# Filler matmuls on TensorE around the routing wait before the expert loop

A Trainium2 kernel in raw Bass, reviewed for correctness before it was run.

## The reference

~~~python
import jax, jax.numpy as jnp
from jax import lax
import numpy as np
D_MODEL = 1024
BATCH = 1
SEQ = 256
DEPTH = 2
N_MIXERS = 2
N_A_LAYERS = (DEPTH + 1) // 2
N_B_LAYERS = DEPTH // 2
RMS_EPS = 1e-6
RWKV_HEAD = 64
RWKV_HEADS = D_MODEL // RWKV_HEAD
LORA_DECAY = 64
LORA_AAA = 64
LORA_GATE = 160
RWKV_GN_EPS = 64e-5
N_SHIFT = 6
RET_HEADS = 4
RET_QK = D_MODEL // RET_HEADS
RET_V = 2 * RET_QK
RET_CHUNK = 128
ROPE_BASE = 10000.0
D_FF = 2816
N_EXPERTS = 8
TOP_K = 2
D_FF_EXPERT = 3584
kernel_name = "hybrid_rwkv7_retnet_moe"
def rmsnorm(x, g):
    xf = x.astype(jnp.float32)
    y = xf * lax.rsqrt(jnp.mean(xf * xf, axis=-1, keepdims=True) + RMS_EPS)
    return (y * g.astype(jnp.float32)).astype(x.dtype)
def token_shift(x):
    return jnp.pad(x, ((0, 0), (1, 0), (0, 0)))[:, :-1]
def rwkv7_time_mix(h, mu, wr, wk, wv, wo, w0, w1, w2, a0, a1, a2, g1, g2,
                   k_k, k_a, r_k, gn_w, gn_b):
    B, T, D = h.shape
    H, N = RWKV_HEADS, RWKV_HEAD
    f32 = jnp.float32
    dx = token_shift(h) - h
    xr = h + dx * mu[0]
    xw = h + dx * mu[1]
    xk = h + dx * mu[2]
    xv = h + dx * mu[3]
    xa = h + dx * mu[4]
    xg = h + dx * mu[5]
    r = xr @ wr
    k = xk @ wk
    v = xv @ wv
    w = -jax.nn.softplus(-(w0 + jnp.tanh(xw @ w1) @ w2)) - 0.5
    a = jax.nn.sigmoid(a0 + (xa @ a1) @ a2)
    g = jax.nn.sigmoid(xg @ g1) @ g2
    kk = (k * k_k).reshape(B, T, H, N).astype(f32)
    kk = kk / jnp.maximum(jnp.sqrt(jnp.sum(kk * kk, axis=-1, keepdims=True)), 1e-12)
    k = k * (1.0 + (a - 1.0) * k_a)
    def heads_tm(t):
        return t.astype(f32).reshape(B, T, H, N).transpose(1, 0, 2, 3)
    decay = jnp.exp(-jnp.exp(w.astype(f32)))
    a_h = heads_tm(a)
    kk_t = kk.transpose(1, 0, 2, 3)
    xs = (heads_tm(r), heads_tm(decay), heads_tm(k), heads_tm(v), -kk_t, kk_t * a_h)
    def step(S, inp):
        r_t, d_t, k_t, v_t, aa_t, bb_t = inp
        sa = jnp.einsum('bhvk,bhk->bhv', S, aa_t)
        S = S * d_t[:, :, None, :] + sa[..., :, None] * bb_t[..., None, :] \
            + v_t[..., :, None] * k_t[..., None, :]
        y = jnp.einsum('bhvk,bhk->bhv', S, r_t)
        return S, y
    S0 = jnp.zeros((B, H, N, N), f32)
    _, y = lax.scan(step, S0, xs)
    y = y.transpose(1, 0, 2, 3)
    mean = jnp.mean(y, axis=-1, keepdims=True)
    var = jnp.mean(jnp.square(y - mean), axis=-1, keepdims=True)
    y = ((y - mean) * lax.rsqrt(var + RWKV_GN_EPS)).reshape(B, T, D)
    y = y * gn_w.astype(f32) + gn_b.astype(f32)
    rh = r.astype(f32).reshape(B, T, H, N)
    kh = k.astype(f32).reshape(B, T, H, N)
    vh = v.astype(f32).reshape(B, T, H, N)
    bonus = jnp.sum(rh * kh * r_k.astype(f32), axis=-1, keepdims=True) * vh
    y = y + bonus.reshape(B, T, D)
    return ((y.astype(h.dtype) * g) @ wo).astype(h.dtype)
def rotate_every_two(t):
    t1 = t[..., ::2]
    t2 = t[..., 1::2]
    return jnp.stack((-t2, t1), axis=-1).reshape(t.shape)
def retention_rotation(t):
    T = t.shape[1]
    angle = 1.0 / (ROPE_BASE ** jnp.linspace(0.0, 1.0, RET_QK // 2, dtype=jnp.float32))
    angle = jnp.repeat(angle, 2)
    pos = jnp.arange(T, dtype=jnp.float32)
    ang = pos[:, None] * angle[None, :]
    sin = jnp.sin(ang)[None, :, None, :]
    cos = jnp.cos(ang)[None, :, None, :]
    return t * cos + rotate_every_two(t) * sin
def retention_mix(h, wq, wk, wv, wg, wo):
    B, T, D = h.shape
    H, dk, dv, C = RET_HEADS, RET_QK, RET_V, RET_CHUNK
    NC = T // C
    f32 = jnp.float32
    q = (h @ wq).astype(f32).reshape(B, T, H, dk)
    k = (h @ wk).astype(f32).reshape(B, T, H, dk) * (dk ** -0.5)
    v = (h @ wv).astype(f32).reshape(B, T, H, dv)
    g = h @ wg
    q = retention_rotation(q)
    k = retention_rotation(k)
    lg = jnp.log(1.0 - 2.0 ** (-5.0 - jnp.arange(H, dtype=f32)))
    n = jnp.arange(C, dtype=f32)
    diff = n[:, None] - n[None, :]
    intra = jnp.where(diff >= 0, jnp.exp(lg[:, None, None] * jnp.maximum(diff, 0.0)), 0.0)
    q_decay = jnp.exp(lg[:, None] * (n[None, :] + 1.0))
    k_decay = jnp.exp(lg[:, None] * (C - 1.0 - n[None, :]))
    chunk_decay = jnp.exp(lg * C)
    def chunks(t):
        return t.reshape(B, NC, C, H, t.shape[-1]).transpose(1, 0, 3, 2, 4)
    def step(R, inp):
        qc, kc, vc = inp
        s = jnp.einsum('bhcd,bhmd->bhcm', qc, kc) * intra[None]
        o = jnp.einsum('bhcm,bhme->bhce', s, vc) \
            + jnp.einsum('bhcd,bhde->bhce', qc, R) * q_decay[None, :, :, None]
        R = R * chunk_decay[None, :, None, None] \
            + jnp.einsum('bhmd,bhme->bhde', kc * k_decay[None, :, :, None], vc)
        return R, o
    R0 = jnp.zeros((B, H, dk, dv), f32)
    _, o = lax.scan(step, R0, (chunks(q), chunks(k), chunks(v)))
    o = o.transpose(1, 0, 3, 2, 4).reshape(B, T, H, dv)
    o = o * lax.rsqrt(jnp.mean(o * o, axis=-1, keepdims=True) + RMS_EPS)
    o = o.reshape(B, T, H * dv).astype(h.dtype)
    return ((jax.nn.silu(g) * o) @ wo).astype(h.dtype)
def swiglu(x, w1, w3, w2):
    return (jax.nn.silu(x @ w1) * (x @ w3)) @ w2
def moe_swiglu(h, router, w1, w3, w2):
    B, T, D = h.shape
    xt = h.reshape(B * T, D)
    logits = (xt @ router).astype(jnp.float32)
    top_val, top_idx = lax.top_k(logits, TOP_K)
    gates = jax.nn.softmax(top_val, axis=-1)
    combine = jnp.sum(jax.nn.one_hot(top_idx, N_EXPERTS, dtype=jnp.float32) * gates[..., None], axis=1)
    out = jnp.zeros((B * T, D), jnp.float32)
    for e in range(N_EXPERTS):
        out = out + combine[:, e:e + 1] * swiglu(xt, w1[e], w3[e], w2[e]).astype(jnp.float32)
    return out.astype(h.dtype).reshape(B, T, D)
def setup_inputs(seed: int = 0) -> dict:
    key = jax.random.key(seed)
    ks = iter(jax.random.split(key, 48))
    D = D_MODEL
    NA, NB = N_A_LAYERS, N_B_LAYERS
    H, N = RWKV_HEADS, RWKV_HEAD
    def nrm(shape, scale):
        return jax.random.normal(next(ks), shape, jnp.float32) * scale
    def uni(shape, lo, hi):
        return jax.random.uniform(next(ks), shape, jnp.float32, lo, hi)
    inp = {}
    inp["x"] = nrm((BATCH, SEQ, D), 1.0)
    inp["norm_mix"] = 1.0 + nrm((DEPTH, D), 0.02)
    inp["norm_ffn"] = 1.0 + nrm((DEPTH, D), 0.02)
    inp["norm_final"] = 1.0 + nrm((D,), 0.02)
    inp["a_mu"] = uni((NA, N_SHIFT, D), 0.0, 1.0)
    inp["a_wr"] = nrm((NA, D, D), D ** -0.5)
    inp["a_wk"] = nrm((NA, D, D), D ** -0.5)
    inp["a_wv"] = nrm((NA, D, D), D ** -0.5)
    inp["a_wo"] = nrm((NA, D, D), D ** -0.5)
    inp["a_w0"] = uni((NA, D), -6.0, 1.0)
    inp["a_w1"] = nrm((NA, D, LORA_DECAY), D ** -0.5)
    inp["a_w2"] = nrm((NA, LORA_DECAY, D), 0.1 * LORA_DECAY ** -0.5)
    inp["a_a0"] = nrm((NA, D), 0.1)
    inp["a_a1"] = nrm((NA, D, LORA_AAA), D ** -0.5)
    inp["a_a2"] = nrm((NA, LORA_AAA, D), 0.1 * LORA_AAA ** -0.5)
    inp["a_g1"] = nrm((NA, D, LORA_GATE), D ** -0.5)
    inp["a_g2"] = nrm((NA, LORA_GATE, D), LORA_GATE ** -0.5)
    inp["a_kk"] = 0.85 + nrm((NA, D), 0.05)
    inp["a_ka"] = 1.0 + nrm((NA, D), 0.05)
    inp["a_rk"] = nrm((NA, H, N), 0.1)
    inp["a_gn_w"] = 1.0 + nrm((NA, D), 0.02)
    inp["a_gn_b"] = nrm((NA, D), 0.02)
    inp["b_wq"] = nrm((NB, D, RET_HEADS * RET_QK), D ** -0.5)
    inp["b_wk"] = nrm((NB, D, RET_HEADS * RET_QK), D ** -0.5)
    inp["b_wv"] = nrm((NB, D, RET_HEADS * RET_V), D ** -0.5)
    inp["b_wg"] = nrm((NB, D, RET_HEADS * RET_V), D ** -0.5)
    inp["b_wo"] = nrm((NB, RET_HEADS * RET_V, D), (RET_HEADS * RET_V) ** -0.5)
    inp["f_w1"] = nrm((NA, D, D_FF), D ** -0.5)
    inp["f_w3"] = nrm((NA, D, D_FF), D ** -0.5)
    inp["f_w2"] = nrm((NA, D_FF, D), D_FF ** -0.5)
    inp["m_router"] = nrm((NB, D, N_EXPERTS), D ** -0.5)
    inp["m_w1"] = nrm((NB, N_EXPERTS, D, D_FF_EXPERT), D ** -0.5)
    inp["m_w3"] = nrm((NB, N_EXPERTS, D, D_FF_EXPERT), D ** -0.5)
    inp["m_w2"] = nrm((NB, N_EXPERTS, D_FF_EXPERT, D), D_FF_EXPERT ** -0.5)
    return inp
def reference(x, norm_mix, norm_ffn, norm_final,
              a_mu, a_wr, a_wk, a_wv, a_wo, a_w0, a_w1, a_w2, a_a0, a_a1, a_a2,
              a_g1, a_g2, a_kk, a_ka, a_rk, a_gn_w, a_gn_b,
              b_wq, b_wk, b_wv, b_wg, b_wo,
              f_w1, f_w3, f_w2,
              m_router, m_w1, m_w3, m_w2):
    h = x
    for i in range(DEPTH):
        j = i // N_MIXERS
        u = rmsnorm(h, norm_mix[i])
        if i % N_MIXERS == 0:
            h = h + rwkv7_time_mix(u, a_mu[j], a_wr[j], a_wk[j], a_wv[j], a_wo[j],
                                   a_w0[j], a_w1[j], a_w2[j], a_a0[j], a_a1[j], a_a2[j],
                                   a_g1[j], a_g2[j], a_kk[j], a_ka[j], a_rk[j],
                                   a_gn_w[j], a_gn_b[j])
        else:
            h = h + retention_mix(u, b_wq[j], b_wk[j], b_wv[j], b_wg[j], b_wo[j])
        u = rmsnorm(h, norm_ffn[i])
        c = i // 2
        if i % 2 == 0:
            h = h + swiglu(u, f_w1[c], f_w3[c], f_w2[c]).astype(h.dtype)
        else:
            h = h + moe_swiglu(u, m_router[c], m_w1[c], m_w3[c], m_w2[c])
    return rmsnorm(h, norm_final)
_drawn_inputs = setup_inputs
def setup_inputs(seed=0):
    import zlib
    import numpy as np
    out = dict(_drawn_inputs(seed))
    spreads = {}
    factors = {'norm_final': 2.992, 'a_w1': 4.64, 'a_w2': 4.962}
    for name, (base, spread) in spreads.items():
        noise = np.random.default_rng([zlib.crc32(name.encode()), seed]).standard_normal(out[name].shape)
        drawn = base * np.exp(spread * noise) if base else spread * noise
        out[name] = __import__('jax').numpy.asarray(drawn.astype(out[name].dtype))
    for name, factor in factors.items():
        out[name] = (out[name] * factor).astype(out[name].dtype)
    return out
~~~

## The kernel before

This version passed the check below.

Parts that the change does not touch are left out, as marked.

~~~python
import math
from contextlib import ExitStack
import numpy as np
import concourse.bass as bass
from concourse import mybir
F32 = mybir.dt.float32
F32R = mybir.dt.float32r
I32 = mybir.dt.int32
ALU = mybir.AluOpType
ACT = mybir.ActivationFunctionType
AX = mybir.AxisListType
P = 128
D = 1024
T = 256
KT = D // P
TT = T // P
EPS = 1e-6
GN_EPS = 64e-5
NH, HN = 16, 64
NP = NH // 2
CH = 64
NC = T // CH
LEVELS = 6
FF = 2816
FT = FF // P
RH, RK, RV = 4, 256, 512
NE = 8
FE = 3584
FJ = FE // 512
SLOT = 4096
R_SLOTS = 10
UNIT = 2048
RING = 6
PAIRS, M_PAIRS = 3, 6
U_W2 = FT
U_Q = U_W2 + FT // 2
U_K = U_Q + RH
U_V = U_K + RH
U_G = U_V + 8
U_O = U_G + 8
PRE = U_O + 8
E_UNITS = 6 * FJ
FIRST = 4
EXTRA = 3
AHEAD = 4
NI = NE + EXTRA
assert E_UNITS % RING == 0 and E_UNITS % M_PAIRS == 0
C_ID, C_ONE, C_TRI, C_IOTA, C_TIE, C_EIDX = 0, 128, 256, 384, 512, 576
C_COLS = 592
(V_NM0, V_NF0, V_NM1, V_NF1, V_MU, V_W0, V_A0, V_KK, V_KA, V_RK) = (0, 1, 2, 3, 4, 10, 11, 12, 13, 14)
P_ROUTER = 15 * KT
P_COLS = P_ROUTER + KT * NE
Q_BO, Q_MASK, Q_SEL, Q_MU, Q_EYE, Q_LOW0, Q_UP0, Q_LEV = 0, 128, 256, 258, 322, 386, 450, 514
Q_COLS = Q_LEV + (LEVELS - 1) * 64
# ... lines 55 to 94 left out
def build(nc, x, consts, qconsts, tabs, params, rows, rstream, pstream, mstream, out):
    ctx = ExitStack()
    with ctx:
        def sb(name, cols, dt=F32):
            return ctx.enter_context(nc.sbuf_tensor(name, [P, cols], dt))
        def sem(name):
            return ctx.enter_context(nc.semaphore(name))
        PAIR_COLS, WORK = PAIRS * 2 * UNIT, 25088
        with nc.sbuf_tensor("mem", [P, RING * UNIT + PAIR_COLS + WORK], F32) as mem:
# ... lines 104 to 106 left out
        with nc.sbuf_tensor("work", [P, WORK], F32) as work:
# ... lines 108 to 115 left out
        sent = nc.dram_tensor("sent", ((NI + 1) * P, D), F32, kind="Internal").ap()
        back = nc.dram_tensor("back", ((NI + 1) * P, D), F32, kind="Internal").ap()
        ps = ctx.enter_context(nc.psum_tensor("ps", [P, 8, 512], F32))
        def slot(p):
            return mem[:, p * SLOT:(p + 1) * SLOT]
        def unit(i):
            p = (i + FIRST) % RING
            return ring[:, p * UNIT:(p + 1) * UNIT]
        def pair(i):
            n = i % (M_PAIRS if i >= PRE else PAIRS)
            base, at = (pairs_r, n * 2 * UNIT) if n < PAIRS else (workr, 12288 + (n - PAIRS) * 2 * UNIT)
            return base[:, at:at + UNIT], base[:, at + UNIT:at + 2 * UNIT]
# ... lines 128 to 141 left out
        BK = blk(0, 2).rearrange("p (n c x t) -> p n c x t", n=NP, c=NC, x=2)
        BKT = blk(2, 2).rearrange("p (n c k) -> p n c k", n=NP, c=NC)
        BKh = blk(8, 2).rearrange("p (n c k) -> p n c k", n=NP, c=NC)
        UV = blk(12, 2).rearrange("p (c h v) -> p c h v", c=NC, h=NH)
        gtok = blk(14).rearrange("p (t d) -> p t d", t=TT)
        vtok_r = blk(15).rearrange("p (t d) -> p t d", t=TT)
        AR = blk(16, 2).rearrange("p (n c x t) -> p n c x t", n=NP, c=NC, x=2)
# ... lines 149 to 199 left out
        ST = wk(20480, 1536, "h c", h=RH)
# ... lines 201 to 325 left out
        J_R = (18, 19, 24, 25)
# ... lines 327 to 359 left out
        GN_STEPS = 8
# ... lines 361 to 392 left out
        def _(sp):
# ... lines 394 to 408 left out
            for i in (0, 1, 4, 5, 2, 3):
                if i == 2:
                    sp.wait_ge(s_acc, 3)
                sp.dma_start(unit(i), pstream[i]).then_inc(s_w[i % RING], 16)
            peeled = (PRE - RING) % RING
            for i in range(RING, RING + peeled):
                sp.wait_ge(s_lo, i - RING + 1)
                sp.dma_start(unit(i), pstream[i]).then_inc(s_w[i % RING], 16)
            with sp.Fori(0, (PRE - RING - peeled) // RING) as g:
                for j in range(RING):
                    i = RING + peeled + j
# ... lines 420 to 422 left out
            with sp.Fori(0, NE * E_UNITS // RING) as g:
                for j in range(RING):
                    i = PRE + j
                    sp.wait_ge(s_lo, g * RING + (i - RING + 1))
                    sp.dma_start(unit(i), mstream[bass.ds(g * RING + j, 1), :, :].rearrange(
# ... lines 428 to 430 left out
            for n in range(EXTRA):
                with sp.If(extras > n):
                    e = sp.value_load(itab[0:1, n + 1:n + 2], min_val=0, max_val=NE - 1)
                    base = PRE + (NE + n) * E_UNITS
                    with sp.Fori(0, E_UNITS // RING) as g:
                        for j in range(RING):
# ... lines 437 to 502 left out
        def _(a):
# ... lines 504 to 529 left out
            def split(i):
                a.wait_ge(s_w[i % RING], 16 * (i // RING + 1))
                if i >= PAIRS:
                    a.wait_ge(s_pu, i - PAIRS + 1)
                act_f(pair(i)[0], unit(i), ACT.Copy).then_inc(s_hi, 1)
            norm_squares()
            a.wait_ge(s_c, 32)
# ... lines 537 to 638 left out
            for j in rjobs:
# ... lines 640 to 660 left out
                elif kind == "t":
                    t, kg = i // 4, i % 4
                    a.wait_ge(s_rj, rnum[j[:2]] + 1)
                    act_f(ogTh[:, 4 * kg:4 * kg + 4, t * P:(t + 1) * P], bank.rearrange("p (k s) -> p k s", k=4),
                          ACT.Copy).then_inc(s_rA, 1)
            for i in range(U_O + PAIRS, PRE):
                split(i)
            def split_first(i):
                a.wait_ge(s_w[i % RING], 16 * (i // RING + 1))
                act_f(pair(i)[0], unit(i), ACT.Copy).then_inc(s_hi, 1)
            def routing_gain(c):
                a.wait_ge(s_nt, turns_for(3, c))
# ... lines 673 to 675 left out
            act_f(grow.rearrange("p (b n) -> p b n", b=2), ps[:, 2:4, :], ACT.Copy).then_inc(s_gr, 1)
            split_first(PRE)
            quarter_square(3, 0)
            quarter_square(3, 1)
# ... lines 680 to 687 left out
            for t in range(TT):
                act_f(xn_[:, t, :], xn_[:, t, :], ACT.Copy, scale=sd[:, 6 + t:7 + t]).then_inc(s_xn, 1)
            a.wait_ge(s_pu, PRE)
            for i in range(PRE + 1, PRE + AHEAD):
                split_first(i)
            a.wait_ge(s_dt, 1)
# ... lines 694 to 699 left out
            def store_output(items):
                a.wait_ge(s_pu, items * E_UNITS + PRE)
                a.wait_ge(s_yw, items * 16 + 16)
                act_f(ysb[:, 0:512], ps[:, 4, :], ACT.Copy)
# ... lines 704 to 710 left out
            def item(e, last):
                def split_e(lo, hi):
                    for n in range(lo, hi):
                        i = PRE + n
                        a.wait_ge(s_w[i % RING], e * (16 * E_UNITS // RING) + 16 * (i // RING + 1))
                        a.wait_ge(s_pu, e * E_UNITS + (i - M_PAIRS + 1))
                        act_f(pair(i)[0], unit(i), ACT.Copy).then_inc(s_hi, 1)
                def act_high(i):
                    a.wait_ge(s_gp, e * FJ + (i + 1))
# ... lines 720 to 762 left out
        def _(v):
            chain = [0]
            V = nc.vector
# ... lines 766 to 815 left out
            def split(i):
                v.wait_ge(s_hi, i + 1)
                V.tensor_tensor(pair(i)[1], unit(i), pair(i)[0].bitcast(F32), ALU.subtract).then_inc(s_lo, 1)
            v.wait_ge(s_x, 16)
            norm_scale(0, xn0)
# ... lines 821 to 1060 left out
            for i in range(2, 8):
                gated_low(i)
            for i in range(U_O + PAIRS, PRE):
                split(i)
            def gain_quarter(pos):
# ... lines 1066 to 1070 left out
            def routing_gain(c):
                v.wait_ge(s_nt, turns_for(3, c))
                for k in (4 * c + 2, 4 * c + 3):
                    V.tensor_scalar(uT3[:, k, :], turned(3, k), vec(V_NF1, k), None, ALU.mult).then_inc(s_uTd, 1)
            split(PRE)
            quarter_add(3, 0)
            quarter_add(3, 1)
# ... lines 1078 to 1159 left out
            def gathered_low(before):
                for g in range(2):
                    v.wait_ge(s_xh, before + g + 1)
                    V.tensor_tensor(xeTl[:, 4 * g:4 * g + 4, :], ps[:, 2 + g, :].rearrange("p (k s) -> p k s", k=4),
                                    xeTh[:, 4 * g:4 * g + 4, :].bitcast(F32), ALU.subtract).then_inc(s_xl, 1)
            split(PRE + 1)
            gathered_low(0)
            split(PRE + 2)
            split(PRE + 3)
            v.wait_ge(s_de, 1)
            link(V.tensor_scalar(rw(50, 2), rw(48, 2), 1.0, None, ALU.add))
# ... lines 1171 to 1184 left out
            def item(e, last):
                def split_e(lo, hi):
                    for n in range(lo, hi):
                        i = PRE + n
                        v.wait_ge(s_hi, e * E_UNITS + (i + 1))
                        V.tensor_tensor(pair(i)[1], unit(i), pair(i)[0].bitcast(F32), ALU.subtract).then_inc(s_lo, 1)
                def act_low(i):
                    v.wait_ge(s_ga, e * FJ + (i + 1))
# ... lines 1193 to 1252 left out
            V.scalar_tensor_tensor(out=xn_[:, 1, :], in0=hv[:, 1, :], scalar=r[:, 1:2], in1=gfin, op0=ALU.mult,
                                   op1=ALU.mult).then_inc(s_fin, 1)
        @block.tensor
        def _(pe):
            owed = []
            def M(*args, **kw):
                ins = nc.tensor.matmul(*args, **kw)
                if owed:
                    ins.then_inc(owed.pop(), 1)
                return ins
            def transposes_x():
                pe.wait_ge(s_xn, 2)
                for q in range(4):
                    for k in (2 * q, 2 * q + 1):
                        for t in range(TT):
                            ins = nc.tensor.transpose(ps[:, q, (k % 2) * T + t * P:(k % 2) * T + (t + 1) * P],
                                                      xn0[:, t, k * P:(k + 1) * P], ident)
                    ins.then_inc(s_nt, 1)
            def turn(n, c, t):
                pe.wait_ge(s_h, 4 * (n - 1) + quarters[n].index((c, t)) + 1)
                for k in range(4 * c, 4 * c + 4):
                    ins = nc.tensor.transpose(turned(n, k)[:, t * P:(t + 1) * P], hv[:, t, k * P:(k + 1) * P], ident)
                    if owed:
                        ins.then_inc(owed.pop(), 1)
# ... lines 1277 to 1401 left out
            for j in jobs:
# ... lines 1403 to 1413 left out
                if kind == "B":
                    if c == 0:
                        pe.wait_ge(s_BKh, 1)
                    for i in range(2):
                        for x_ in range(NC):
                            ins = nc.tensor.transpose(jbank(j, i)[:, x_ * P:(x_ + 1) * P], BKh[:, 2 * c + i, x_, :], ident)
                elif kind == "Z":
                    pe.wait_ge(s_z, 1)
# ... lines 1422 to 1434 left out
                elif kind in "MN":
                    A_ = lambda i, r, p_: AR[r, p_, 2 * c + i, 0, :]
                    B_ = lambda i, r, p_: BK[r, p_, 2 * c + i, 1 - i, :]
# ... lines 1438 to 1482 left out
                elif kind == "Y":
                    if c == 0:
                        state_part(j)
                    wait_stored(("U", 2 * c + 1, 0))
                    for hd in range(NH):
                        p_ = hd // 2
                        for i in range(2):
                            o = slice(64 * i, 64 * i + 64)
                            ins = M(jbank(j, hd % 2)[o, p_ * 64:(p_ + 1) * 64], Qm[2 * c + i][:, place(hd), 64:128],
                                    UV[:, 2 * c + i, hd, :], start=(p_ == 0 and c == 0 and i == 0), stop=True,
                                    skip_group_check=True)
                elif kind == "G":
                    pe.wait_ge(s_yg, c + 1)
                    yf = yS[:, c].rearrange("p h v -> p (h v)")
                    for k in range(KT):
                        ins = nc.tensor.transpose(jbank(j, k // 4)[:, k % 4 * P:(k % 4 + 1) * P], yf[:, k * P:(k + 1) * P], ident)
                ins.then_inc(s_job, 1)
            pe.wait_ge(s_ygT, 4)
            mixer_output(1)
            turn(1, 0, 0)
            turn(1, 1, 0)
            mixer_output(3, (1, 0, 1))
            def split_unit(i, dims, **sizes):
                pe.wait_ge(s_lo, i + 1)
                return tuple(z.rearrange(f"p ({dims}) -> p {dims}", **sizes) for z in pair(i))
            u_half(1, 0)
            for f in range(FT):
                w = split_unit(f, "k g n", k=KT, g=2)
                if f >= 2:
                    pe.wait_ge(s_ft, f - 1)
                order = [(i, k) for i in range(2) for k in range(KT)]
                if f == 0:
                    order = [(i, 4 * c + k) for c in range(2) for i in range(2) for k in range(4)]
                for i, k in order:
                    if f == 0 and (i, k) == (1, 0):
                        turn(1, 1, 1)
                    if f == 0 and i == 0 and k >= 4:
                        u_tile(1, k)
                    if f == 1 and (i, k) == (1, 0):
                        root_row(1)
                    bank = hidden_banks(f)[:, i, :]
                    M(bank, w[0][:, k, i, :], uT2[1][:, k, :, :].rearrange("p x t -> p (x t)"), start=(k == 0),
                      stop=False, skip_group_check=True)
                    ins = M(bank[:, 0:T], w[1][:, k, i, :], uT2[1][:, k, 0, :], start=False, stop=(k == KT - 1),
                            skip_group_check=True)
                ins.then_inc(s_fh, 1)
                owed.append(s_pu)
            def ffn_output(f, c, t):
                w = split_unit(U_W2 + f // 2, "g n", g=2)
                pe.wait_ge(s_fal, f + 1)
                return M3(ps[:, 4 + 2 * c + t, :], parts((hTh, hTl), f, slice(t * P, (t + 1) * P)),
                          parts(w, f % 2, slice(c * 512, (c + 1) * 512)),
                          start=(f == 0), stop=(f == FT - 1), skip_group_check=True)
            for f in range(FT - 4):
                for c, t in quarters[2]:
                    ins = ffn_output(f, c, t)
                if f % 2:
                    ins.then_inc(s_pu, 1)
            for c, t in quarters[2]:
                for f in range(FT - 4, FT):
                    if f == FT - 1 and c:
                        for turn_t in ((0, 1), (0,))[t]:
                            turn(2, t, turn_t)
                    ins = ffn_output(f, c, t)
                    if (c, t) == (1, 1) and f == FT - 3:
                        ins.then_inc(s_pu, 1)
                ins.then_inc(s_acc, 1)
            owed.append(s_pu)
            u_half(2, 0)
            uT_ = (uT2[2][:, :, 0, :], uT2[2][:, :, 1, :])
            for j in rjobs:
                kind, i, who = j
                if kind == "t":
                    break
                n = rnum[j[:2]]
                bank = ps[:, n % 8, :]
                if n >= 8:
                    pe.wait_ge(*rstored(rjobs[n - 8][:2]))
                if kind in "qk":
                    w = split_unit((U_Q if kind == "q" else U_K) + i, "k y n", k=KT, y=2)
                    order = [(y, k) for y in range(2) for k in range(KT)]
                    if n == 0:
                        order = [(y, 4 * c + k) for c in range(2) for y in range(2) for k in range(4)]
                    if n == 7:
                        pe.wait_ge(s_rd, 1)
                    for y, k in order:
                        if n == 0 and (y, k) == (1, 0):
                            turn(2, 1, 1)
                        if n == 0 and y == 0 and k >= 4:
                            u_tile(2, k)
                        if n == 1 and (y, k) == (1, 0):
                            root_row(2)
                        ins = M3(bank[:, y * T:(y + 1) * T], parts(w, k, y), parts(uT_, k),
                                 start=(k == 0 and (n > 0 or y == 0)), stop=(k == KT - 1), skip_group_check=True)
                    owed.append(s_pu)
                elif kind in "vg":
                    if i % 2:
                        ins = None
                    else:
                        u0 = (U_V if kind == "v" else U_G) + i
                        pe.wait_ge(*rstored(rjobs[n - 7][:2]))
                        for half in range(2):
                            w = split_unit(u0 + half, "k n", k=4)
                            for t in range(TT):
                                for q in range(4):
                                    k = 4 * half + q
                                    ins = M3(ps[:, (n + t) % 8, :], parts(uT_, k, slice(t * P, (t + 1) * P)),
                                             parts(w, q), start=(k == 0), stop=(k == KT - 1))
                                if half:
                                    ins.then_inc(s_rj, 1)
                                elif t:
                                    ins.then_inc(s_pu, 1)
                        owed.append(s_pu)
                        ins = None
                elif kind == "s":
                    pe.wait_ge(*rstored(("k", i)))
                    for y in range(2):
                        M(bank[:, 0:256], kTr[:, i, y, 0:P], qTr[:, i, y, :], start=(y == 0), stop=(y == 1))
                    for y in range(2):
                        ins = M(bank[:, 256:384], kTr[:, i, y, P:T], qTr[:, i, y, P:T], start=(y == 0), stop=(y == 1))
                elif kind == "o":
                    t, hd = i // 4, i % 4
                    if i == 0:
                        pe.wait_ge(*rstored(("s", RH - 1)))
                        pe.wait_ge(*rstored(("v", 7)))
                    for c in range(2):
                        cs = slice(c * 256, (c + 1) * 256)
                        vs = slice(hd * RV + c * 256, hd * RV + (c + 1) * 256)
                        ins = M(bank[:, cs], ST[:, hd, t * P:(t + 1) * P], vtok[:, 0, vs], start=True, stop=(t == 0))
                        if t:
                            ins = M(bank[:, cs], ST[:, hd, 256:384], vtok[:, 1, vs], start=False, stop=True)
                if ins is not None:
                    ins.then_inc(s_rj, 1)
            def turn_gated(t):
                for kg in range(4):
                    pe.wait_ge(*rstored(("o", 4 * t + kg)))
                    for q in range(4):
                        k = 4 * kg + q
                        ins = nc.tensor.transpose(ps[:, rnum["t", 4 * t + kg] % 8, q * P:(q + 1) * P],
                                                  og[:, t, k * P:(k + 1) * P], ident)
                    ins.then_inc(s_rj, 1)
            def retention_output(k, c, t):
                w = split_unit(U_O + k // 2, "g n", g=2)
                if k % 4 == 0:
                    pe.wait_ge(*rstored(("t", 4 * t + k // 4)))
                if k == 0:
                    pe.wait_ge(*rstored(("t", 2 * t + 1)))
                return M3(quarter_bank(3, c, t), parts((ogTh, ogTl), k, slice(t * P, (t + 1) * P)),
                          parts(w, k % 2, slice(c * 512, (c + 1) * 512)),
                          start=(k == 0), stop=(k == 15), skip_group_check=True)
            def retention_outputs(k, t):
                for c in range(2):
                    ins = retention_output(k, c, t)
                if t and k % 2:
                    ins.then_inc(s_pu, 1)
            turn_gated(0)
            for k in range(4):
                retention_outputs(k, 0)
            turn_gated(1)
            for k in (4, 5):
                retention_outputs(k, 0)
            for k in range(6):
                retention_outputs(k, 1)
            for k in range(6, 12):
                for t in range(TT):
                    retention_outputs(k, t)
            pe.wait_ge(s_gd4, 1)
            pe.wait_ge(*rstored(("t", 7)))
            for g in range(2):
                ins = M(ps[:, 2 + g, :], ones, gdiag[:, 4 * g:4 * g + 4, :], start=True, stop=True)
            ins.then_inc(s_gn, 1)
            for c, t in quarters[3]:
                for k in range(12, 16):
                    if k == 15 and c:
                        if t:
                            pe.wait_ge(s_uTa, 22)
                            pe.wait_ge(s_uTd, 22)
                            turn(3, 1, 0)
                        else:
                            turn(3, 0, 0)
                            turn(3, 0, 1)
                    ins = retention_output(k, c, t)
                    if (c, t) == (1, 1) and k == 13:
                        ins.then_inc(s_pu, 1)
                ins.then_inc(s_acc, 1)
            owed.append(s_pu)
            def router(t, c):
                for k in range(4 * c, 4 * c + 4):
                    ins = M(ps[:, 3, 8 * t:8 * t + 8], uT3[:, k, t * P:(t + 1) * P],
                            par[:, P_ROUTER + 8 * k:P_ROUTER + 8 * k + 8], start=(k == 0 and t == 0), stop=(k == KT - 1),
                            skip_group_check=True)
                return ins
            pe.wait_ge(s_gr, 1)
            router(0, 0)
            turn(3, 1, 1)
            router(1, 0)
            pe.wait_ge(s_uTa, 24)
            pe.wait_ge(s_uTd, 24)
            router(0, 1)
            router(1, 1).then_inc(s_lg, 1)
            pe.wait_ge(s_ms2, 1)
            tri = cst[:, C_TRI:C_TRI + P]
            m0, m1 = rw(96, 8), rw(104, 8)
            M(ps[:, 7, 32:40], tri, m0, start=True, stop=True)
            M(ps[:, 7, 40:48], ones, m0, start=True, stop=False)
            M(ps[:, 7, 40:48], tri, m1, start=False, stop=True)
            M(ps[:, 7, 48:56], ones, m0, start=True, stop=False)
            M(ps[:, 7, 48:56], ones, m1, start=False, stop=True).then_inc(s_cum, 1)
            def gather_first():
                pe.wait_ge(s_oh, 1)
                pe.wait_ge(s_xn, 4)
                for g in range(2):
                    for q in range(4):
                        k = 4 * g + q
                        for t in range(TT):
                            ins = M(ps[:, 2 + g, q * P:(q + 1) * P], xn_[:, t, k * P:(k + 1) * P], oh[:, t, :],
                                    start=(t == 0), stop=(t == TT - 1))
                    ins.then_inc(s_xg, 1)
            gather_first()
            pe.wait_ge(s_tabr, 1)
            extras = pe.value_load(itab[0:1, 0:1], min_val=0, max_val=EXTRA)
            def item(e, last):
                def units(n, dims, **sizes):
                    pe.wait_ge(s_lo, e * E_UNITS + (PRE + n + 1))
                    return tuple(z.rearrange(f"p ({dims}) -> p {dims}", **sizes) for z in pair(PRE + n))
                def hidden(j, i, done):
                    for half in range(2):
                        w = units(first_unit(j) + 2 * i + half, "k n", k=4)
                        for q in range(4):
                            k = 4 * half + q
                            ins = M3(ps[:, 2 * (j % 2) + i, :], parts((xeTh, xeTl), k), parts(w, q),
                                     start=(k == 0), stop=(k == KT - 1))
                        if half == 0:
                            ins.then_inc(s_pu, 1)
                    ins.then_inc(done, 1)
                    owed.append(s_pu)
                def gather_next():
                    pe.wait_ge(s_xe, e * 16 + 16)
                    for g in range(2):
                        for q in range(4):
                            k = 4 * g + q
                            ins = nc.tensor.transpose(ps[:, 2 + g, q * P:(q + 1) * P], xe[:, k * P:(k + 1) * P], ident)
                        ins.then_inc(s_xg, 1)
                def transpose_act(i):
                    pe.wait_ge(s_ma, e * FJ + (i + 1))
                    if i >= 2:
                        pe.wait_ge(s_gd, e * FJ + (i - 1))
                    for g in range(4):
                        ins = nc.tensor.transpose(ps[:, 6 + i % 2, g * P:(g + 1) * P],
                                                  act[:, i % 2, g * P:(g + 1) * P], ident)
                        if owed:
                            ins.then_inc(owed.pop(), 1)
                    ins.then_inc(s_gp, 1)
                def output(i, halves_=(0, 1)):
                    pe.wait_ge(s_gd, e * FJ + (i + 1))
                    if i == 0:
                        pe.wait_ge(s_ye, e + 1)
                    for half in halves_:
                        w = units(first_unit(i + 1) + 4 * (i < FJ - 1) + half, "g n", g=2)
                        for g in range(2):
                            for c in range(2):
                                ins = M3(ps[:, 4 + c, :], parts((actTh, actTl), i % 2, 2 * half + g),
                                         parts(w, g, slice(c * 512, (c + 1) * 512)),
                                         start=(i == 0 and half == 0 and g == 0),
                                         stop=(i == FJ - 1 and half == 1 and g == 1), skip_group_check=True)
                        ins.then_inc(s_pu, 1)
                def output_by_halves(i):
                    pe.wait_ge(s_gd, e * FJ + (i + 1))
                    w = [units(first_unit(i + 1) + half, "g n", g=2) for half in range(2)]
                    for c in range(2):
                        for half in range(2):
                            for g in range(2):
                                ins = M3(ps[:, 4 + c, :], parts((actTh, actTl), i % 2, 2 * half + g),
                                         parts(w[half], g, slice(c * 512, (c + 1) * 512)),
                                         start=False, stop=(half == 1 and g == 1), skip_group_check=True)
                        ins.then_inc(s_lo6, 1)
                pe.wait_ge(s_xl, e * 2 + 2)
                if last:
                    pe.wait_ge(s_hot, 1)
                    for t in range(TT):
                        ins = nc.tensor.transpose(ps[:, 2, t * P:(t + 1) * P], hot[:, t, :], ident)
                    ins.then_inc(s_hotp, 1)
                for j in range(FJ):
                    if last and j == 1:
                        pe.wait_ge(s_hotT, 1)
                    if j >= 2:
                        pe.wait_ge(s_ma, e * FJ + (j - 1))
                    hidden(j, 0, s_w1)
                    if j:
                        transpose_act(j - 1)
                    hidden(j, 1, s_w3)
                    if 0 < j < FJ - 1:
                        output(j - 1)
                output(FJ - 2, (0,))
                transpose_act(FJ - 1)
                output(FJ - 2, (1,))
                if last:
                    output_by_halves(FJ - 1)
                else:
                    gather_next()
                    output(FJ - 1)
            with pe.Fori(0, extras + (NE - 1)) as e:
                item(e, False)
            item(extras + (NE - 1), True)
            for c in range(2):
                mine = [x for x in spread if x[0] == c]
                cs = slice(c * 512, (c + 1) * 512)
                if c:
                    pe.wait_ge(s_ylo, 1)
                pe.wait_ge(s_yh, c + 1)
                for _, t, bank in mine:
                    M(ps[:, bank, :], hotT[:, t * P:(t + 1) * P], yh[:, cs], start=True, stop=False)
                pe.wait_ge(s_ylo, c + 1)
                for _, t, bank in mine:
                    M(ps[:, bank, :], hotT[:, t * P:(t + 1) * P], yl[:, cs], start=False, stop=True).then_inc(s_last, 1)
def kernel(**inputs):
    import concourse.bacc as _bacc
    from concourse.bass_utils import run_bass_kernel_spmd as _run
    g = {k: np.asarray(v) for k, v in inputs.items()}
    def cols(w, n=512):
        k_, n_ = w.shape
        return w.reshape(k_ // P, P, n_ // n, n).transpose(2, 1, 0, 3).reshape(n_ // n, P, k_ // P * n)
    def halves(w):
        return cols(w).reshape(-1, P, 2, UNIT).transpose(0, 2, 1, 3).reshape(-1, P, UNIT)
    def rows_of(w):
        return w.reshape(-1, 2, P, D).transpose(0, 2, 1, 3).reshape(-1, P, 2 * D)
    lora = np.zeros((2, P, SLOT), np.float32)
    first = np.concatenate([g["a_w1"][0], g["a_a1"][0], g["a_g1"][0]], axis=1)
    lora[0, :, :KT * 288] = cols(first, 288)[0]
    lora[0, :64, KT * 288:KT * 288 + D] = g["a_w2"][0]
    lora[0, 64:, KT * 288:KT * 288 + D] = g["a_a2"][0]
    lora[1, :, :D] = g["a_g2"][0, :P]
    lora[1, :32, D:2 * D] = g["a_g2"][0, P:]
    rstream = np.concatenate([lora] + [cols(g[n][0]) for n in ("a_wk", "a_wr", "a_wv", "a_wo")])
    w13 = np.stack([g[n][0].reshape(KT, P, FT, P) for n in ("f_w1", "f_w3")], axis=3)
    w13 = w13.transpose(2, 1, 0, 3, 4).reshape(FT, P, UNIT)
    def parity(w):
        return w.reshape(D, RH, RK // 2, 2).transpose(0, 1, 3, 2).reshape(D, D)
    pstream = np.concatenate([w13, rows_of(g["f_w2"][0]), cols(parity(g["b_wq"][0]), RK),
                              cols(parity(g["b_wk"][0]), RK), halves(g["b_wv"][0]), halves(g["b_wg"][0]),
                              rows_of(g["b_wo"][0])])
    mstream = np.empty((NE, 3 * FJ, 2, P, UNIT), np.float32)
    at1 = [0, 2] + [5 + 3 * i for i in range(FJ - 2)]
    at2 = [4 + 3 * i for i in range(FJ - 1)] + [3 * FJ - 1]
    for e in range(NE):
        mstream[e, at1] = halves(g["m_w1"][0, e]).reshape(FJ, 2, P, UNIT)
        mstream[e, [i + 1 for i in at1]] = halves(g["m_w3"][0, e]).reshape(FJ, 2, P, UNIT)
        mstream[e, at2] = rows_of(g["m_w2"][0, e]).reshape(FJ, 2, P, UNIT)
    mstream = mstream.reshape(NE * E_UNITS, P, UNIT)
    vecs = np.concatenate([g["norm_mix"][0:1], g["norm_ffn"][0:1], g["norm_mix"][1:2], g["norm_ffn"][1:2],
                           g["a_mu"][0], g["a_w0"], g["a_a0"], g["a_kk"], g["a_ka"], g["a_rk"].reshape(1, D)])
    params = np.concatenate([vecs.reshape(15, KT, P).transpose(2, 0, 1).reshape(P, 15 * KT),
                             g["m_router"][0].reshape(KT, P, NE).transpose(1, 0, 2).reshape(P, KT * NE)], axis=1)
    rows = np.concatenate([g["a_gn_w"], g["a_gn_b"], g["norm_final"][None]])
    consts, qconsts, tabs = const_tables()
    arrays = {"x": g["x"].reshape(TT, P, D).transpose(1, 0, 2), "consts": consts, "qconsts": qconsts, "tabs": tabs,
              "params": params, "rows": rows, "rstream": rstream, "pstream": pstream, "mstream": mstream}
    arrays = {k: np.ascontiguousarray(v) for k, v in arrays.items()}
    nc = _bacc.Bacc("TRN2", target_bir_lowering=False, num_devices=1)
    aps = [nc.dram_tensor(k, v.shape, mybir.dt.from_np(v.dtype), kind="ExternalInput").ap() for k, v in arrays.items()]
    out = nc.dram_tensor("out", (P, TT, D), F32, kind="ExternalOutput").ap()
    build(nc, *aps, out)
    r = _run(nc, [arrays], core_ids=[0])
    return r.results[0]["out"].reshape(P, TT, D).transpose(1, 0, 2).reshape(1, T, D)
~~~

## The change

While VectorE turns the router logits into a top-2 choice, TensorE has nothing to do, and an idle array falls back to its slow clock before the gather and the expert matmuls begin. The change adds a helper, `keep_clocked(n)`, that issues `n` full-width matmuls whose product nobody uses. Nine follow the router logits and three follow the cumulative-count matmuls. They read the last split weight unit of the dense part, which is already in SBUF, and write PSUM bank 5, which the first expert's output later starts afresh.

~~~diff
--- before.py
+++ after.py
@@ -1679,16 +1679,21 @@
             pe.wait_ge(s_uTa, 24)
             pe.wait_ge(s_uTd, 24)
             router(0, 1)
             router(1, 1).then_inc(s_lg, 1)
+            def keep_clocked(n):
+                for _ in range(n):
+                    nc.tensor.matmul(ps[:, 5, :], pair(PRE - 1)[0][:, 0:P], pair(PRE - 1)[0][:, 0:512], start=True, stop=True)
+            keep_clocked(9)
             pe.wait_ge(s_ms2, 1)
             tri = cst[:, C_TRI:C_TRI + P]
             m0, m1 = rw(96, 8), rw(104, 8)
             M(ps[:, 7, 32:40], tri, m0, start=True, stop=True)
             M(ps[:, 7, 40:48], ones, m0, start=True, stop=False)
             M(ps[:, 7, 40:48], tri, m1, start=False, stop=True)
             M(ps[:, 7, 48:56], ones, m0, start=True, stop=False)
             M(ps[:, 7, 48:56], ones, m1, start=False, stop=True).then_inc(s_cum, 1)
+            keep_clocked(3)
             def gather_first():
                 pe.wait_ge(s_oh, 1)
                 pe.wait_ge(s_xn, 4)
                 for g in range(2):
~~~

## The check

The check is the build for the chip, then a run in the instruction-level simulator with its race detector on. The run must end, and the outputs must be finite and agree with the reference within bounds. The ways it can end:

A. it passes
B. a data race: two accesses to the same memory (SBUF, PSUM or DRAM) that nothing orders, a PSUM bank conflict among them
C. a semaphore race: a wait that different increments can meet, or an increment or clear that is not ordered with a wait and can change what the wait sees
D. deadlock or hang: instructions wait on each other for ever, whether the build finds the cycle, the simulator stops, or the run times out
E. NaN or inf turns up in an output or on the way
F. wrong values: finite, but they differ from the reference by more than the check allows
G. a read of memory that was never written or still holds another tile's data, or an access out of bounds
H. the build refuses the kernel: no space, an operand or instruction that the hardware rules do not allow, or a check of the builder such as low-precision accumulation
I. the chip stops the program with an error

## The review, before the run

**Purpose.** The Trainium skill's TensorE page says the array returns to half clock after an idle window of about 3.4 µs, so the aim is sound. The fillers add an SBUF read and a PSUM write. They have no wait and no increment of their own.

**SBUF operand, the main risk.** The constants give `U_W2`=22, `U_Q`=33, `U_K`=37, `U_V`=41, `U_G`=49, `U_O`=57 and `PRE`=65. `pair(PRE - 1)` is therefore `pair(64)`. It lies below `PRE`, so n = 64 % `PAIRS` = 64 % 3 = 1: the slot of `pairs_r` at column 4096. The fillers read columns 4096 to 4607 of it, the start of the high half.

The next users of these slots are the first expert's units, taken modulo `M_PAIRS` = 6:
- Unit 65 gives 5, which lies in `workr`.
- Unit 66 gives 0.
- Unit 67 gives 1, the same slot as `pair(64)`.
- Unit 68 gives 2.

ScalarE writes these high halves early: `for i in range(PRE + 1, PRE + AHEAD): split_first(i)` covers 66, 67 and 68. `split_first(67)` writes all of `pair(67)[0]`, including the columns the fillers read.

**What orders that write.** `split_first` has only the DMA wait on `s_w`. The slot's release is the single `a.wait_ge(s_pu, PRE)` ahead of the loop. The 65th `s_pu` increment is the one left by `owed.append(s_pu)` after the `quarters[3]` loop. The first `M` in `router(0, 0)` pops it. That is before `turn(3, 1, 1)`, before the other router matmuls and before both `keep_clocked` calls. The slot has been declared free when the fillers start reading it.

Another edge could still close the gap, so the others were checked:
- The load of unit 67 waits on `s_lo` for unit 61, long past.
- `s_xn` runs from ScalarE to TensorE and is signalled before the splits, so it does not hold ScalarE back.
- `a.wait_ge(s_dt, 1)` comes after the splits in ScalarE's order.
- `s_cum` is incremented before the last three fillers, so no wait on it could cover them.
- The next TensorE increment after those three is `s_xg` in `gather_first`. The ScalarE lines that could use it lie after the splits.
- Lines 680 to 687 are hidden, but they precede the `s_xn` scalings, and `gather_first` waits `s_xn` ≥ 4 before it can raise `s_xg`. A wait there for `s_xg` would deadlock.

The three later fillers are unordered with `split_first(67)` whatever the hidden lines hold. The first nine would need a hidden wait on `s_cum`.

**Timing.** After `s_uTa` reaches 24, ScalarE runs two 1024-column scalings and unit 66's 2048-column copy, then starts unit 67. At the ScalarE page's 0.83 ns per element this is about 4 µs. TensorE meanwhile runs nine fillers, then waits for `s_ms2`, then issues three more. Real overlap is plausible, and a happens-before check needs none.

**PSUM bank 5.** TensorE is its next writer, in `output`, with `start=True` on the first matmul, after `s_ye`. Earlier readers of the mixer quarters have finished: `turn(3, 1, 1)` waits for the last `s_h`. Readers of the transposed tiles are covered by `s_uTa` and `s_uTd` ≥ 24. The counts go to bank 7 and the logits to bank 3. No conflict is visible here.

**Semaphores.** The helper calls `nc.tensor.matmul` directly, not `M`, so it takes no entry from `owed`. Every count is unchanged, and no new wait can hang.

**Shapes and contents.** The stationary operand is 128×128 float32r and the moving one 128×512. The output is one full bank, legal like the neighbouring matmuls. The slot was written by `split(64)`, so nothing is uninitialised.

**Numerics.** The product is discarded whether it comes from unit 64 or 67. Values should stay right, so only the ordering is at fault.

**Least trusted place:** the operand `pair(PRE - 1)[0]` in `keep_clocked`, read after its release on `s_pu`.

A 5%, B 91%, C 1%, D 0.5%, E 0.5%, F 0.5%, G 1%, H 0.5%, I 0%.

Forecast: B.

## The result

The version failed with a data race.

~~~text
RaceCondition: Single-core race (core 0)
WRITE(pairs_r) without proper synchronization with prior op READ(pairs_r) which is PE instruction #3835, but this WRITE is only synchronized with PE instructions through #3814.
Prior Instruction I-7807 :  PE Matmult out=[dt.float32@ps_set+2560:[[4096, 128], [1, 512]]] in=[dt.float32r@pairs_r_set+4096:[[12288, 128], [1, 512]], dt.float32r@pairs_r_set+4096:[[12288, 128], [1, 128]]] start_tensor_calc=True stop_tensor_calc=True tile_size=(128, 128) tile_position=(0, 0) 
Current Instruction I-1250 : ACT Activation wait:S[weights_1]>=192 out=[dt.float32r@pairs_r_set+4096:[[12288, 128], [1, 2048]]] in=[dt.float32@ring_set+10240:[[12288, 128], [1, 2048]], 0, 1, 0] func=ActivationFunctionType.Copy  update:S[high_parts_ready]++1
~~~

## The repair

A later version passed the same check. Against the failing version:

~~~diff
--- before.py
+++ after.py
@@ -1676,19 +1676,19 @@
             router(0, 0)
             turn(3, 1, 1)
             router(1, 0)
             pe.wait_ge(s_uTa, 24)
             pe.wait_ge(s_uTd, 24)
             router(0, 1)
             router(1, 1).then_inc(s_lg, 1)
             def keep_clocked(n):
                 for _ in range(n):
-                    nc.tensor.matmul(ps[:, 5, :], pair(PRE - 1)[0][:, 0:P], pair(PRE - 1)[0][:, 0:512], start=True, stop=True)
+                    nc.tensor.matmul(ps[:, 5, :], ogTh[:, 0, 0:P], ogTh[:, 0:2, :], start=True, stop=True)
             keep_clocked(9)
             pe.wait_ge(s_ms2, 1)
             tri = cst[:, C_TRI:C_TRI + P]
             m0, m1 = rw(96, 8), rw(104, 8)
             M(ps[:, 7, 32:40], tri, m0, start=True, stop=True)
             M(ps[:, 7, 40:48], ones, m0, start=True, stop=False)
             M(ps[:, 7, 40:48], tri, m1, start=False, stop=True)
             M(ps[:, 7, 48:56], ones, m0, start=True, stop=False)
             M(ps[:, 7, 48:56], ones, m1, start=False, stop=True).then_inc(s_cum, 1)
~~~

## Why

**The slot.** `pair(PRE - 1)` is `pair(64)`. It is below `PRE`, so its index is 64 % `PAIRS` = 1 and its high half starts at column 4096 of `pairs_r`. The tool's read matches: a PE matmul with both operands at `pairs_r_set+4096` and its output at `ps_set+2560`, which is 5 × 512, bank 5. That is a filler of `keep_clocked`.

**The writer.** The activation waits for `weights_1` to reach 192. In `split_first` the semaphore is `s_w[i % RING]` and the count is `16 * (i // RING + 1)`, so i % 6 = 1 and i // 6 = 11, giving i = 67. Its source agrees: (67 + 4) % 6 = 5, and 5 × 2048 = 10240 in `ring_set`. From `PRE` on the pair index is taken modulo `M_PAIRS`, and 67 % 6 = 1, the same slot. The write covers 2048 columns, including the 512 that the fillers read.

**The missing order.** ScalarE runs `split_first` for units 66 to 68 after `a.wait_ge(s_pu, PRE)`. The increments of `s_pu` number 22 for the first FFN units, 11 for `U_W2`, 8 for queries and keys, 16 for values and gates, and 8 for `U_O`: 65 in all. The 65th is the one left by `owed.append(s_pu)` after the `quarters[3]` loop. The first `M` of `router(0, 0)` pops it. Before the change this was sound, since no later TensorE line read unit 64. The change adds reads after the release, and nothing makes ScalarE's copy of unit 67 wait for their end.

**The numbers in the message.** From that first `M` to the end of `router(1, 1)` there are 20 matmuls and transposes. #3835 is 21 past #3814. If #3814 is that `M`, the read is the first or second filler, depending on whether a wait takes a number. If a hidden ScalarE wait on `s_nt` carried the knowledge to the end of `turn(3, 1, 1)`, it can be as late as the ninth. Either way it is one of the nine before `pe.wait_ge(s_ms2, 1)`. The last three come after five more matmuls, too late for #3835. They have the same fault, though the tool stopped before naming them.

**The repair.** It changes one line, the matmul in `keep_clocked`. Both operands now come from `ogTh`: `ogTh[:, 0, 0:P]` and `ogTh[:, 0:2, :]`. TensorE has already waited for the writes of those columns, through `pe.wait_ge(*rstored(("t", 4 * t + k // 4)))` in `retention_output`. The fillers no longer touch `pairs_r`, so the release on `s_pu` is again the last word on that slot. This cures the race for all twelve fillers, because both calls share the helper. The counts of nine and three, bank 5 and `start=True` stay as they were and have no part in the fault. The position of the calls also stays; it mattered because it lies after the release of the slot that the old operand read.

**Not settled.** The layout of `ogTh` is in lines left out. That nothing overwrites it unordered during the fillers rests on the later version passing the check. Which of the nine fillers is #3835 stays open. Whether the fillers keep the clock up is not shown by any run. Giving up the last `s_pu` only after the fillers would also order the write, but it would hold ScalarE's splits back (not run).

## On a chip

The missing order is real on a chip too: the Trainium skill's "Trainium Architecture — The Big Picture" says the engines run in parallel and that unsynchronised access to the same memory is a hazard, so ScalarE may overwrite the columns while TensorE reads them. By the code no output should suffer, because the filler product is discarded and the first expert's `output` begins bank 5 again with `start=True`. No chip run is shown.

## The review in hindsight

The review was right, in both letter and place. The deciding step was to compare two indices under their different moduli, 64 % 3 and 67 % 6, and then to find where the slot is given back: "The first `M` in `router(0, 0)` pops it." The tool named exactly the write it predicted, unit 67's copy on ScalarE.

Its search for an edge that could still save the fillers was also useful. It noted that `s_cum` fires before the last three and that the `s_xg` increments of `gather_first` cannot come before ScalarE's scalings. It was firm only about those three and kept a reserve for the first nine because of hidden lines. The tool's read is one of the first nine, so no hidden wait covered them.

The estimate of about 4 µs before ScalarE starts unit 67 was not needed and is not confirmed: the message speaks of ordering and gives no times.

## What to carry to other kernels

When reads of an existing buffer are added, find the increment that tells another engine the buffer is free, and check that the new reads come before it in program order and have finished when it fires. A release can sit on an earlier instruction than expected, as here where an owed increment rides on the next matmul. A read whose result is thrown away still needs this order. Compute the slot index for old and new owners separately when the modulus changes between phases.
